# A change to a kernel

A Trainium2 kernel in Tile. Each change is traced through the code before it is run; then its result is given, and at the end why.

## The inputs

From the reference program:

~~~python
D_MODEL = 1024
BATCH = 1
SEQ = 512
DEPTH = 1
POOL_WINDOWS = (2, 4, 8, 16)
POOL_GROUPS = 4
POOL_GROUP_DIM = 128
POOL_WIDTH = POOL_GROUPS * POOL_GROUP_DIM
ATTN_HEADS = 8
ATTN_HEAD_DIM = 128
ATTN_WIDTH = ATTN_HEADS * ATTN_HEAD_DIM
KV_DIM = ATTN_HEAD_DIM
IDX_HEADS = 4
IDX_DIM = 64
TOPK_MAX = 256
Q_BLOCK = 128
N_BUCKETS = 32
MAX_DISTANCE = 128
N_MEM = 256
MEM_HEADS = 4
MEM_HEAD_DIM = 128
MEM_WIDTH = MEM_HEADS * MEM_HEAD_DIM
D_FF = -(-8 * D_MODEL // (3 * 256)) * 256
EPS = 1e-6
IN_SPLITS = (POOL_WIDTH, ATTN_WIDTH, KV_DIM, KV_DIM, IDX_HEADS * IDX_DIM, IDX_DIM, IDX_HEADS, D_MODEL, D_MODEL)
IN_WIDTH = sum(IN_SPLITS)
DEPTH_2 = 2
HEAD_DIM = 64
ATTN_WIDTH_2 = D_MODEL
N_Q_HEADS = ATTN_WIDTH_2 // HEAD_DIM
N_KV_HEADS = N_Q_HEADS // 4
Q_PER_KV = N_Q_HEADS // N_KV_HEADS
KV_WIDTH = N_KV_HEADS * HEAD_DIM
WINDOW = 128
ATTN_BLOCK = 128
D_INNER = D_MODEL
SSM_HEAD_DIM = 64
N_SSM_HEADS = D_INNER // SSM_HEAD_DIM
N_SSM_GROUPS = 2
D_STATE = 128
def setup_inputs(seed=0):
    out = dict(first_inputs(seed))
    for name, value in second_inputs(seed + 1).items():
        if name != "x":
            out[name + "_2"] = value
    return out
def setup_inputs(seed=0):
    import zlib
    import numpy as np
    out = dict(_drawn_inputs(seed))
    spreads = {}
    factors = {'norm_mix_post': 3.158,
     'pool_scale': 2.955,
     'norm_mem_pre': 3.69,
     'norm_mem_post': 3.562,
     'norm_ffn_pre': 3.335,
     'norm_ffn_post': 4.828,
     'conv_b_2': 7.653,
     'd_skip_2': 3.964,
     'ssm_norm_w_2': 24.552,
     'sinks_2': 4.912}
    for name, (base, spread) in spreads.items():
        noise = np.random.default_rng([zlib.crc32(name.encode()), seed]).standard_normal(out[name].shape)
        drawn = base * np.exp(spread * noise) if base else spread * noise
        out[name] = __import__('jax').numpy.asarray(drawn.astype(out[name].dtype))
    for name, factor in factors.items():
        out[name] = (out[name] * factor).astype(out[name].dtype)
    return out
~~~

## The kernel

This version passes the check below. Parts that the changes do not touch are left out, as marked.

~~~python
import math
from contextlib import ExitStack
import numpy as np
import concourse.bass as bass
from concourse import mybir
F32 = mybir.dt.float32
F32R = mybir.dt.float32r
AF = mybir.ActivationFunctionType
ALU = mybir.AluOpType
P = 128
S = 512
D = 1024
KD = D // P
NEG = -1.0e30
D_FF = 2816
KF = D_FF // P
ALPHA = 4.0 ** 0.25
TAIL = {"mix": 4, "mem": 8, "ffn": 2, "l0": 3, "l1": 3}
SLOPES = [2.0 ** (-0.5 * h) for h in range(1, 17)]
VEC = {}
def _vec_layout():
    off = 0
# ... lines 23 to 33 left out
NVEC = _vec_layout()
class Unit:
    def __init__(self, tiles):
        self.tiles = tiles
    def __getitem__(self, idx):
        c = idx[1]
        o = c.start // S
        return self.tiles[o][:, c.start - o * S : c.stop - o * S]
class Kern:
    SLOTS = {"G": 34, "R": 34, "acc": 2, "sq": 2, "ht": 2, "rs": 2}
    HALVES = (slice(0, 256), slice(256, 512))
    def __init__(self, ctx, tc, aps, taps=None):
        self.ctx, self.tc, self.nc, self.a = ctx, tc, tc.nc, aps
        self.taps = taps or {}
        pool = lambda name, **kw: ctx.enter_context(tc.tile_pool(name=name, **kw))
        self.cp = pool("const", bufs=1)
        self.wp = pool("wts", bufs=3)
        self.rp = pool("acts", bufs=1)
        self.sp = pool("small", bufs=1)
        self.pp = pool("psum", bufs=1, space=bass.MemoryType.PSUM)
        self.dp = pool("scratch", bufs=1, space=bass.MemoryType.DRAM)
        self.n = 0
    def nm(self, s):
        self.n += 1
        return f"{s}_{self.n}"
    def f(self, tag, dt=F32):
        return self.rp.tile([P, S], dt, tag=tag, bufs=self.SLOTS[tag], name=self.nm(tag))
    def r(self, tag):
        return self.f(tag, F32R)
    def s(self, tag, shape, bufs=1, dt=F32):
        return self.sp.tile(list(shape), dt, tag=tag, bufs=bufs, name=self.nm(tag))
    def ps(self, tag="mm"):
        return self.pp.tile([P, S], F32, tag=tag, bufs={"mm": 4, "lg": 2, "tr": 2}[tag], name=self.nm("ps" + tag))
    def col(self, name, j):
        off, n = VEC[name]
        return self.vec[:, off + j : off + j + 1]
    def tap(self, name, tiles):
        if name in self.taps:
            for k, t in enumerate(tiles):
                self.nc.sync.dma_start(self.taps[name][k], t)
    def weights(self, src, n=1024, pool=False):
        nc = self.nc
        raw = self.wp.tile([P, 1024], F32, tag="wraw", bufs=3, name=self.nm("wraw"))
        nc.sync.dma_start(raw[:, :n], src)
        hi = self.wp.tile([P, 1024], F32R, tag="whi", bufs=3, name=self.nm("whi"))
        lo = self.wp.tile([P, 1024], F32R, tag="wlo", bufs=3, name=self.nm("wlo"))
        nc.scalar.copy(hi[:, :n], raw[:, :n])
        eng = nc.gpsimd if pool else nc.vector
        for o in range(0, n, 512):
            c = slice(o, min(o + 512, n))
            eng.tensor_tensor(lo[:, c], raw[:, c], hi[:, c].bitcast(F32), ALU.subtract)
        return hi, lo
    def held(self, src, tag, n=1024):
        nc = self.nc
        raw = self.wp.tile([P, 1024], F32, tag="wraw", bufs=3, name=self.nm("wraw"))
        nc.sync.dma_start(raw[:, :n], src)
        his, los = [], []
        for o in range(0, n, S):
            w = min(S, n - o)
            hi, lo = self.r(tag), self.r(tag)
            self.split(raw[:, o : o + w], hi[:, :w], lo[:, :w])
            his.append(hi)
            los.append(lo)
        return Unit(his), Unit(los)
    def split(self, src, hi, lo, scale=None):
        nc = self.nc
        if scale is None:
            nc.scalar.copy(hi, src)
            nc.vector.tensor_tensor(lo, src, hi.bitcast(F32), ALU.subtract)
        else:
            nc.scalar.activation(hi, src, AF.Copy, scale=scale)
            nc.vector.scalar_tensor_tensor(lo, src, scale, hi.bitcast(F32), ALU.mult, ALU.subtract)
    def pair(self, src, tag, scale=None, w=S):
        hi, lo = self.r(tag), self.r(tag)
        self.split(src[:, :w], hi[:, :w], lo[:, :w], scale)
        return hi, lo
    def mm3(self, out, w, xs, m=P, start=True, stop=True, woff=0):
        nc = self.nc
        whi, wlo = w
        n = len(xs)
        for k, (xh, xl) in enumerate(xs):
            c = slice(woff + k * m, woff + (k + 1) * m)
            nc.tensor.matmul(out, whi[:, c], xh, start=start and k == 0, stop=False)
            nc.tensor.matmul(out, whi[:, c], xl, start=False, stop=False)
        for k, (xh, xl) in enumerate(xs):
            c = slice(woff + k * m, woff + (k + 1) * m)
            nc.tensor.matmul(out, wlo[:, c], xh, start=False, stop=stop and k == n - 1)
    def proj(self, src, xs, n=1024, m=P, cols=slice(0, S), w=None):
        w = w or self.weights(src, n)
        pt = self.ps()
        xs = [(a[:, cols], b[:, cols]) for a, b in xs]
        o = pt[:m, : xs[0][0].shape[1]]
        self.mm3(o, w, xs, m)
        return o
    def sumsq(self, src, acc, first, eng=None):
        nc = self.nc
        if first:
            self.last_sq = nc.scalar.activation(acc, src, AF.Square)
        else:
            t = self.f("sq")[:, : acc.shape[1]]
            self.last_sq = nc.scalar.activation(t, src, AF.Square)
            (eng or nc.gpsimd).tensor_tensor(acc, acc, t, ALU.add)
    def rstd(self, rs, acc, eps, scale=1.0):
        nc = self.nc
        pt = self.ps("tr")[:, : acc.shape[1]]
        nc.tensor.matmul(pt, self.ones, acc, start=True, stop=True)
        self.inv_sqrt(rs, pt, acc, eps, scale)
    def inv_sqrt(self, rs, src, u, eps, scale=1.0):
        nc = self.nc
        nc.vector.tensor_scalar(u, src, scale, eps, ALU.mult, ALU.add)
        if self.last_sq is None:
            nc.scalar.activation(rs, src, AF.Ln, bias=self.epst[eps], scale=scale)
        else:
            with self.tc.issue_after(self.last_sq.ins):
                nc.scalar.preload_act_table_set("natural_log_exp_and_others")
            with self.tc.issue_after(nc.cur_bb.bb.instructions[-1]):
                nc.scalar.activation(rs, src, AF.Ln, bias=self.epst[eps], scale=scale)
        nc.scalar.activation(rs, rs, AF.Exp, scale=-0.5)
        y = self.f("sq")[:, : rs.shape[1]]
        nc.scalar.activation(y, rs, AF.Square)
        nc.vector.scalar_tensor_tensor(y, y, -0.5, u, ALU.mult, ALU.mult)
        nc.vector.scalar_tensor_tensor(rs, y, 1.5, rs, ALU.add, ALU.mult)
    def pre_norm(self, gname, h):
        nc = self.nc
        acc, rs = self.f("acc"), self.f("rs")
        def half(c):
            for k in range(KD):
                self.sumsq(self.x[k][:, c], acc[:, c], k == 0, nc.vector)
            self.rstd(rs[:, c], acc[:, c], 1e-6)
            yield 1
            for k in range(KD):
                t = self.f("ht")[:, c]
                nc.vector.scalar_tensor_tensor(t, self.x[k][:, c], self.col(gname, k), rs[:, c], ALU.mult, ALU.mult)
                self.split(t, h[k][0][:, c], h[k][1][:, c])
                yield 1
        return half
    def pairs(self, tag, n=KD):
        return [(self.r(tag), self.r(tag)) for _ in range(n)]
    def pre_scale(self, gname, h):
        nc = self.nc
        acc, rs = self.f("acc"), self.f("G")
        def each(k, c, x):
            g = self.col(gname, k)
            hi, lo = (t[:, c] for t in h[k])
            nc.scalar.activation(hi, x, AF.Copy, scale=g)
            nc.vector.scalar_tensor_tensor(lo, x, g, hi.bitcast(F32), ALU.mult, ALU.subtract)
            self.sumsq(x, acc[:, c], k == 0)
        return each, lambda c: self.rstd(rs[:, c], acc[:, c], 1e-6), rs
    def pump(self, n=99):
        for _ in range(n):
            if next(self.pending, None) is None:
                break
    def tail(self, load, mm, use, chain, n, hold=False):
        full = slice(0, S)
        for j in range(KD - n):
            use(j, full, mm(j, load(j), full))
        a, b = self.HALVES
        ws = {}
        for j in range(KD - n, KD):
            ws[j] = load(j)
            use(j, a, mm(j, ws[j], a))
        if not hold:
            ws[KD - n] = load(KD - n)
        self.pending = chain(a)
        self.pump(1)
        for j in range(KD - n, KD):
            pt = mm(j, ws[j], b)
            if j < KD - 1 and not hold:
                ws[j + 1] = load(j + 1)
            use(j, b, pt)
            self.pump(-(-KD // n))
        self.pump()
        self.pending = chain(b)
        self.pump(1)
    def post_norm(self, load, mm, n, gname, eps, otag, src, each, end=None, hold=False):
        nc = self.nc
        acc, rs = self.f("acc"), self.f("rs")
        os_ = [self.f(otag) for _ in range(KD)]
        def use(j, c, pt):
            nc.scalar.activation(os_[j][:, c], pt, AF.Copy, scale=self.col(gname, j))
            self.sumsq(pt, acc[:, c], j == 0)
        def chain(c):
            self.rstd(rs[:, c], acc[:, c], eps)
            yield 1
            for k in range(KD):
                t, x = os_[k][:, c], src(k, c)
                nc.vector.tensor_tensor(t, t, rs[:, c], ALU.mult)
                nc.vector.tensor_tensor(x, x, t, ALU.add)
                each(k, c, x)
                if k < KD - 1:
                    yield 1
            if end is not None:
                end(c)
            yield 1
        self.tail(load, mm, use, chain, n, hold)
    def load_x(self):
        xs = []
        for k in range(KD):
            t = self.f("G")
            self.nc.sync.dma_start(t, self.a["xT"][k])
            xs.append(t)
        return xs
    def load(self, name, shape, eng=None):
        t = self.cp.tile(list(shape), F32, tag=name, name=name)
        (eng or self.nc.scalar).dma_start(t, self.a[name])
        return t
    def consts(self):
        nc, a = self.nc, self.a
        self.last_sq = None
        nc.scalar.preload_act_table_set("natural_log_exp_and_others")
        self.vec = self.load("vecs", [P, NVEC])
        self.ones = self.cp.tile([P, P], F32, tag="ones", name="ones")
        nc.vector.memset(self.ones, 1.0 / D)
        self.epst = {}
        for i, v in enumerate((1e-6, 4e-6, 1e-5, 4e-5)):
            t = self.cp.tile([P, 1], F32, tag=f"eps{i}", name=f"eps{i}")
            nc.vector.memset(t, v)
            self.epst[v] = t
    def consts2(self):
        eng = self.nc.sync
        self.ident = self.load("ident", [P, P], eng)
        self.cmask = self.load("cmask", [P, P], eng)
        self.invc = self.load("invc", [P, 64], eng)
    def bias_tables(self):
        nc, a = self.nc, self.a
        tab = self.load("table", [32, 8])
        self.tv = self.dp.tile([8, P, 640], F32, tag="ts", name="ts")
        for c in (0, 320):
            oh = self.f("G")[:32, :320]
            nc.scalar.dma_start(oh, a["onehot"][:, c : c + 320])
            pt = self.ps("tr")
            nc.tensor.matmul(pt[:8, :320], tab, oh, start=True, stop=True)
            v = self.f("G")[:8, :320]
            nc.vector.tensor_copy(v, pt[:8, :320])
            nc.scalar.dma_start(self.tv[:, :, c : c + 320], v.unsqueeze(1).broadcast_to([8, P, 320]))
    def toeplitz(self, h):
        t = self.f("G")
        sap = self.tv[:, :, :]
        self.nc.scalar.dma_start(t, bass.AP(tensor=sap.tensor, offset=sap.offset + 127 + 640 * P * h, ap=[[639, P], [1, S]]))
        return t
    def topk_scores(self, i, qi, ki, wtok):
        nc = self.nc
        N = (i + 1) * P
# ... lines 277 to 281 left out
            pt = self.ps("lg")
# ... lines 283 to 293 left out
    def topk_mask(self, score):
        nc = self.nc
        N = score.shape[1]
# ... lines 297 to 307 left out
        nc.vector.tensor_scalar(m, score, thr, None, ALU.is_gt, ALU.add, accum_out=cnt)
# ... lines 309 to 315 left out
        return m
    def softmax_rows(self, pt, bias, pr, sink=None):
        nc = self.nc
        st = self.s("st", (P, 5), 8)
        mx, nm, sm, rc, es = (st[:, j : j + 1] for j in range(5))
        if bias is not None:
            nc.vector.tensor_tensor_reduce(pr, pt, bias, 1.0, -3.0e38 if sink is None else sink, ALU.add, ALU.max, mx)
            src = pr
        else:
            nc.vector.tensor_reduce(mx, pt, mybir.AxisListType.X, ALU.max)
            src = pt
        nc.vector.tensor_scalar(nm, mx, -1.0, None, ALU.mult)
        nc.scalar.activation(pr, src, AF.Exp, bias=nm, accum_out=sm)
        if sink is not None:
            nc.scalar.activation(es, sink, AF.Exp, bias=nm)
            nc.vector.tensor_tensor(sm, sm, es, ALU.add)
        nc.vector.reciprocal(rc, sm)
        nc.vector.tensor_scalar(pr, pr, rc, None, ALU.mult)
    def mixer(self):
        nc, a = self.nc, self.a
        h = self.h
        W = iter(range(32))
        unit = lambda: self.proj(a["w_in"][next(W)], h)
# ... lines 339 to 344 left out
        pt = first[0][0]
        kh, kl = self.r("R"), self.r("R")
# ... lines 347 to 352 left out
        ptw = self.ps("tr")
# ... lines 354 to 362 left out
        def pool_out(g):
            pt = self.ps()
            self.mm3(pt, pwt, [pooled[g]], woff=g * P)
            t = self.f("ht")
            nc.scalar.activation(t, pt, AF.Copy, scale=self.col("pool_scale", g))
            mixed.append(self.pair(t, "R"))
# ... lines 369 to 391 left out
        pt = unit()
# ... lines 393 to 395 left out
        ptv = self.ps("tr")
# ... lines 397 to 413 left out
        def logits(hd):
            tb = self.toeplitz(hd)
            prs = []
            for i in range(4):
                N = (i + 1) * P
                pt = self.ps("lg")[:, :N]
                q = slice(i * P, N)
                qh, ql = qs[hd]
                for n, (l, r) in enumerate(((qh, k[0]), (qh, k[1]), (ql, k[0]))):
                    nc.tensor.matmul(pt, l[:, q], r[:, :N], start=n == 0, stop=n == 2)
                pr = self.f("G")[:, :N]
                nc.gpsimd.tensor_tensor(pr, tb[:, 384 - P * i :], self.cmask if i == 0 else masks[i], ALU.add)
                self.softmax_rows(pt, pr, pr)
                prs.append(pr)
            return prs
        def values(hd, prs):
            pos = self.ps("mm")
            for kt in range(4):
                n = S - kt * P
                ptt = self.ps("tr")
                for i in range(kt, 4):
                    nc.tensor.transpose(ptt[:, (i - kt) * P : (i - kt + 1) * P], prs[i][:, kt * P : (kt + 1) * P], self.ident)
                th, tl = self.r("ht")[:, :n], self.r("sq")[:, :n]
                self.split(ptt[:, :n], th, tl)
                ks = slice(kt * P, (kt + 1) * P)
                o = pos[:, kt * P :]
                nc.tensor.matmul(o, v[0][:, ks], th, start=kt == 0, stop=False, skip_group_check=True)
                nc.tensor.matmul(o, v[0][:, ks], tl, start=False, stop=False, skip_group_check=True)
                nc.tensor.matmul(o, v[1][:, ks], th, start=False, stop=kt == 3, skip_group_check=True)
            return self.pair(pos, "R")
        att, prs = [], None
        for hd in range(9):
            nxt = logits(hd) if hd < 8 else None
            if hd < 8:
                pg = unit()
                t = self.f("R")
                nc.scalar.activation(t, pg, AF.Tanh, scale=0.5)
                ga.append(t)
            if prs is not None:
                att.append(values(hd - 1, prs))
            prs = nxt
        merged = []
        for j in range(8):
            pb = self.proj(a["w_proj_attn"][j], att)
            t = self.f("sq")
            nc.vector.scalar_tensor_tensor(t, ga[j], 1.0, pb, ALU.add, ALU.mult)
            nc.vector.tensor_tensor(t, t, mrg[j], ALU.add)
            merged.append(self.pair(t, "G"))
        self.h = self.pairs("R")
        each, end, self.rs = self.pre_scale("norm_mem_pre", self.h)
        def load(j):
            w = self.weights(a["w_out"][j]) if j < KD - TAIL["mix"] else self.held(a["w_out"][j], "GR"[j % 2])
            if j == 6:
                self.x = self.load_x()
            return w
        self.post_norm(load, lambda j, w, c: self.proj(None, merged, cols=c, w=w),
                       TAIL["mix"], "norm_mix_post", 4e-6, "R", lambda k, c: self.x[k][:, c], each, end, True)
        self.tap("x_mix", self.x)
    def mem_kv(self):
        nc, a = self.nc, self.a
        self.spill = self.dp.tile([8, P, S], F32, tag="spill", name="spill")
        acc, rs = self.f("acc")[:, :256], self.f("rs")[:, :256]
        ms, m, pks = [], [], []
        def load_mem(j):
            t = self.f("R")
            nc.sync.dma_start(t, a["memT"][j])
            ms.extend((t[:, :256], t[:, 256:]))
        def square(k):
            t = self.f("R")[:, :256]
            nc.gpsimd.tensor_tensor(t if k else acc, ms[k], ms[k], ALU.mult)
            if k:
                nc.gpsimd.tensor_tensor(acc, acc, t, ALU.add)
        def raw(src):
            t = self.wp.tile([P, 1024], F32, tag="wraw", bufs=3, name=self.nm("wraw"))
            nc.sync.dma_start(t, src)
            return t
        A, B = self.HALVES
# ... lines 491 to 507 left out
        for j in range(4):
# ... lines 509 to 513 left out
            for k in range(KD):
                nc.tensor.matmul(pt, wk[j][:, k * P : k * P + P], mg[k], start=k == 0, stop=k == 7)
        self.h = self.pairs("G")
        norm = self.pre_norm("norm_mix_pre", self.h)
        self.pending = norm(A)
        self.pump()
        self.rstd(rs, acc, 1e-6)
        rt = self.s("rt", (P, 2))
        pr = self.ps("tr")
        for t in range(2):
            nc.tensor.matmul(pr[:, t : t + 1], acc[:, t * P : (t + 1) * P], self.ones[:, :1], start=True, stop=True)
        self.inv_sqrt(rt, pr[:, :2], self.s("ru", (P, 2)), 1e-6)
        def key(j):
            t = self.f("ht")[:, :256]
            nc.vector.scalar_tensor_tensor(t, pks[j], P ** -0.5, rs, ALU.mult, ALU.mult)
            k = self.r("R")
            self.split(t, k[:, :256], k[:, 256:])
            nc.scalar.dma_start(self.spill[j], k.bitcast(F32))
        pts = [self.ps("lg") for _ in range(2)]
        for c in range(4):
            w = raw(a["w_v_mem"][c])
# ... lines 535 to 538 left out
            if c == 0:
                self.pending = norm(B)
                self.pump(1)
        for j in range(4):
            key(j)
        for t in range(2):
            hi, lo = self.r("R"), self.r("R")
            r = rt[:, t : t + 1]
            nc.scalar.activation(hi, pts[t], AF.Copy, scale=r)
            nc.vector.scalar_tensor_tensor(lo, pts[t], r, hi.bitcast(F32), ALU.mult, ALU.subtract)
            nc.scalar.dma_start(self.spill[4 + 2 * t], hi.bitcast(F32))
            nc.scalar.dma_start(self.spill[5 + 2 * t], lo.bitcast(F32))
    def memory(self):
        nc, a = self.nc, self.a
        h = self.h
        q = self.pairs("G", 4)
        ws = {}
        for c in self.HALVES:
            for j in range(4):
                t = self.f("ht")[:, c]
                if c.start == 0:
                    ws[j] = self.weights(a["w_q_mem"][j]) if j < 3 else self.held(a["w_q_mem"][j], "G")
                nc.vector.tensor_tensor(t, self.proj(None, h, cols=c, w=ws[j]), self.rs[:, c], ALU.mult)
                self.split(t, q[j][0][:, c], q[j][1][:, c])
                if c.start == 0:
                    self.pump(2)
            self.pump()
            if c.start == 0:
                kv = [self.r("G") for _ in range(8)]
                for i in range(8):
                    nc.sync.dma_start(kv[i].bitcast(F32), self.spill[i])
        self.mk = [(t[:, :256], t[:, 256:]) for t in kv[:4]]
        self.mv = [kv[4:6], kv[6:8]]
        def logits(hd):
            kh, kl = self.mk[hd]
            qh, ql = q[hd]
            prs = []
            for i in range(4):
                pt = self.ps("lg")[:, :256]
                qq = slice(i * P, (i + 1) * P)
                for n, (l, r) in enumerate(((qh, kh), (qh, kl), (ql, kh))):
                    nc.tensor.matmul(pt, l[:, qq], r[:, :256], start=n == 0, stop=n == 2)
                pr = self.f("R")[:, :256]
                self.softmax_rows(pt, None, pr)
                prs.append(pr)
            return prs
        def values(hd, prs):
            pos = self.ps("mm")
            for kt in range(2):
                ptt = self.ps("tr")
                for i in range(4):
                    nc.tensor.transpose(ptt[:, i * P : (i + 1) * P], prs[i][:, kt * P : (kt + 1) * P], self.ident)
                th, tl = self.r("ht"), self.r("sq")
                self.split(ptt, th, tl)
                vh, vl = (t[:, hd * P : (hd + 1) * P] for t in self.mv[kt])
                nc.tensor.matmul(pos, vh, th, start=kt == 0, stop=False)
                nc.tensor.matmul(pos, vh, tl, start=False, stop=False)
                nc.tensor.matmul(pos, vl, th, start=False, stop=kt == 1)
            return self.pair(pos, "R")
        att, prs = [], None
        for hd in range(5):
            nxt = logits(hd) if hd < 4 else None
            if prs is not None:
                att.append(values(hd - 1, prs))
            prs = nxt
        self.h = self.pairs("G")
        scale, end, self.rs = self.pre_scale("norm_ffn_pre", self.h)
        self.xd = self.dp.tile([KD, P, S], F32, tag="xd", name="xd")
        def each(k, c, x):
            scale(k, c, x)
            nc.scalar.dma_start(self.xd[k][:, c], x)
        self.post_norm(lambda j: self.weights(a["w_o_mem"][j], 512), lambda j, w, c: self.proj(None, att, cols=c, w=w),
                       TAIL["mem"], "norm_mem_post", 1e-6, "R", lambda k, c: self.x[k][:, c], each, end)
        self.tap("x_mem", self.x)
    def ffn(self):
        nc, a = self.nc, self.a
        h = self.h
        hid = []
        ws = {}
        def unit(name, fb, c):
            if c.stop - c.start == S:
                return self.proj(a[name][fb], h)
            if c.start == 0:
                ws[name, fb] = self.weights(a[name][fb]) if len(ws) < 3 else self.held(a[name][fb], "R")
            return self.proj(None, h, cols=c, w=ws[name, fb])
        def hidden(fb, c):
            hi, lo = (t[:, c] for t in hid[fb])
            rs = self.rs[:, c]
            pg = unit("w_gate", fb, c)
            g = self.f("ht")[:, c]
            nc.vector.tensor_tensor(g, pg, rs, ALU.mult)
            t = self.f("sq")[:, c]
            nc.scalar.activation(t, g, AF.Tanh, scale=0.5)
            nc.vector.scalar_tensor_tensor(g, t, 1.0, g, ALU.add, ALU.mult)
            pu = unit("w_up", fb, c)
            y = self.f("sq")[:, c]
            nc.vector.tensor_tensor(y, pu, rs, ALU.mult)
            nc.vector.tensor_tensor(y, y, g, ALU.mult)
            self.split(y, hi, lo, 0.5)
        hid += self.pairs("R", 2)
        for c in self.HALVES:
            for fb in range(2):
                hidden(fb, c)
                if c.start == 0:
                    self.pump(4)
            self.pump()
        for fb in range(2, KF):
            hid += self.pairs("R" if fb < 17 else "G", 1)
            hidden(fb, slice(0, S))
        def load(j):
            return [self.weights(a["w_down"][j][:, c * P : min(c + 8, KF) * P], min(8, KF - c) * P) for c in (0, 8, 16)]
        def mm(j, w, cols):
            pt = self.ps()[:, : cols.stop - cols.start]
            for i, c in enumerate((0, 8, 16)):
                self.mm3(pt, w[i], [(x[:, cols], y[:, cols]) for x, y in hid[c : c + 8]], start=i == 0, stop=i == 2)
            return pt
        def src(k, c):
            t = self.s("w256", (P, 256), 11)
            nc.scalar.dma_start(t, self.xd[k][:, c])
            return t
        self.h = self.pairs("G")
        self.post_norm(load, mm, TAIL["ffn"], "norm_ffn_post", 1e-6, "G", src,
                       lambda k, c, t: self.split(t, self.h[k][0][:, c], self.h[k][1][:, c]))
    def l2_consts(self):
        nc, a = self.nc, self.a
        self.tril = self.load("tril", [P, P], nc.sync)
        self.dist = self.load("dist", [P, 256], nc.sync)
        self.sinks = self.load("sinks", [P, 32], nc.sync)
        self.small = self.load("small16", [16, 4], nc.sync)
        sel = self.load("sel", [48, 16], nc.sync)
        self.sel = self.cp.tile([48, 16], F32R, tag="selr", name="selr")
        nc.vector.tensor_copy(self.sel, sel)
    def hybrid(self, L):
        nc, a = self.nc, self.a
        W = a["w_in2"][L]
        h = self.h
        e16 = lambda: self.f("G")[:16, :]
        xr, e, uu, sm, dtf, acs, seg = (e16() for _ in range(7))
        nc.scalar.dma_start(seg, a["segs"])
        cw0, _ = VEC[f"conv_w{L}"]
        cwh = self.s("cwh", (P, 60))
        nc.vector.tensor_scalar(cwh, self.vec[:, cw0 : cw0 + 60], 0.5, None, ALU.mult)
        def conv_part(y, j, c, pt, before=None):
            cw = lambda w: cwh[:, w * 12 + j : w * 12 + j + 1]
            n = pt.shape[1]
            z = y[:, c]
            nc.scalar.activation(z, pt, AF.Identity, scale=cw(3), bias=cwh[:, 48 + j : 49 + j])
            for s in (1, 2, 3):
                nc.vector.scalar_tensor_tensor(z[:, s:], pt[:, : n - s], cw(3 - s), z[:, s:], ALU.mult, ALU.add)
                if before is not None:
                    m = before.shape[1]
                    nc.vector.scalar_tensor_tensor(z[:, :s], before[:, m - s :], cw(3 - s), z[:, :s], ALU.mult, ALU.add)
        def conv_end(y, o, c):
            th = self.f("sq")[:, c]
            nc.scalar.activation(th, y[:, c], AF.Tanh)
            nc.vector.scalar_tensor_tensor(o[:, c], th, 1.0, y[:, c], ALU.add, ALU.mult)
        def conv(j, tag):
            c = slice(0, S)
            y, o = self.f("ht"), self.f(tag)
            conv_part(y, j, c, self.proj(W[4 + j], h))
            conv_end(y, o, c)
            return o
        BC = [self.f("R") for _ in range(4)]
# ... lines 702 to 716 left out
        nc.scalar.activation(e, e, AF.Exp, scale=-1.0)
# ... lines 718 to 729 left out
        ahl = self.s("ahl", (48, S), dt=F32R)
        nc.vector.memset(ahl.bitcast(F32), 0.0)
        self.split(acs, ahl[0:16, :], ahl[32:48, :])
        B, C = BC[:2], BC[2:]
        ptd = self.ps("tr")
# ... lines 735 to 741 left out
        pl = self.ps("tr")
# ... lines 743 to 752 left out
            pt = self.ps("lg")
# ... lines 754 to 763 left out
            ptb = self.ps("tr")
# ... lines 765 to 778 left out
                ptx = self.ps("tr")
# ... lines 780 to 788 left out
                pst = self.ps("lg")
# ... lines 790 to 803 left out
        def decay(j):
# ... lines 805 to 808 left out
                pb = self.ps("lg")
# ... lines 810 to 819 left out
            return dfs, ee
        def heads(j, ws, ee):
            g = j // 4
            pyd = self.ps("tr")
# ... lines 824 to 829 left out
            pyo = self.ps("tr")
# ... lines 831 to 838 left out
        def gated_norm(g, acc):
            rs = self.f("rs")
            self.rstd(rs, acc, 4e-5, 2.0)
            for i in range(4 * g, 4 * g + 4):
                t = self.f("ht")
                nc.vector.scalar_tensor_tensor(t, xs[i], self.col(f"ssm_norm{L}", i), rs, ALU.mult, ALU.mult)
                cat[8 + i] = self.pair(t, "R")
        cat = [None] * 16
        acc = None
        ws = decay(0)
# ... lines 849 to 867 left out
        kt = []
# ... lines 869 to 877 left out
        pv = [self.ps("mm") for _ in range(2)]
# ... lines 879 to 890 left out
        for v, pt in zip(vs, pv):
            nc.scalar.copy(v, pt)
        gated_norm(1, acc)
        def scores(t, q):
# ... lines 895 to 909 left out
                    bank = self.ps("lg")
# ... lines 911 to 927 left out
            return prs
        def transposed(prs):
            pts = []
            for half in range(2):
                ptt = self.ps("tr")
# ... lines 933 to 943 left out
            return pts
        def values(j, pts):
            pos = self.ps("mm")
            for kb in range(4):
                for e_ in range(2):
                    pt = pts[e_][kb // 2]
                    pt = pt[:, 256 * (kb % 2) : min(256 * (kb % 2) + 256, pt.shape[1])]
                    c = 256 * (kb % 2) + 64 * (2 * (j // 4) + e_)
                    nc.tensor.matmul(pos[64 * e_ : 64 * e_ + 64, kb * P : kb * P + pt.shape[1]], vs[kb // 2][:, c : c + 64], pt,
                                     start=kb == 0, stop=kb == 3, skip_group_check=True)
            return pos
        def queries(j):
            pt = self.proj(W[16 + j], h)
            qs = [self.r("G") for _ in range(2)]
            for t, r, o in zip(qs, (top, bot), (bot, top)):
                self.split(pt[r], t[r], t[o])
            return qs
        q = queries(0)
        gate, pts = {}, {}
        prs = None
# ... lines 964 to 984 left out
        acc, acc2, rs = self.f("acc"), self.f("acc"), self.f("rs")
        vs = [self.f("G") for _ in range(KD)]
        if L == 0:
            self.h = self.pairs("G")
        def load(j):
            return [self.weights(a["w_out2"][L][j][:, i * 1024 : i * 1024 + 1024]) for i in range(2)]
        def mm(j, w, c):
            pt = self.ps()[:, : c.stop - c.start]
            for i in range(2):
                xs_ = [(cat[q][0][:, c], cat[q][1][:, c]) for q in order[8 * i : 8 * i + 8]]
                self.mm3(pt, w[i], xs_, start=i == 0, stop=i == 1)
            return pt
        def use(j, c, pt):
            v = vs[j][:, c]
            nc.vector.scalar_tensor_tensor(v, h[j][0][:, c].bitcast(F32), ALPHA, pt, ALU.mult, ALU.add)
            nc.vector.scalar_tensor_tensor(v, h[j][1][:, c].bitcast(F32), ALPHA, v, ALU.mult, ALU.add)
            if j == 0:
                nc.gpsimd.tensor_copy(acc[:, c], v)
            else:
                nc.gpsimd.tensor_tensor(acc[:, c], acc[:, c], v, ALU.add)
            self.sumsq(v, acc2[:, c], j == 0)
        def chain(c):
            pm, pq = self.ps("lg")[:, :256], self.ps("tr")[:, :256]
            nc.tensor.matmul(pm, self.ones, acc[:, c], start=True, stop=True)
            nc.tensor.matmul(pq, self.ones, acc2[:, c], start=True, stop=True)
            r, var = rs[:, c], acc2[:, c]
            nc.scalar.activation(acc[:, c], pm, AF.Square)
            nc.vector.tensor_tensor(var, pq, acc[:, c], ALU.subtract)
            nc.vector.tensor_scalar(var, var, 0.0, None, ALU.max)
            self.inv_sqrt(r, var, acc[:, c], 1e-5)
            yield 1
            for k in range(KD):
                v = vs[k][:, c]
                b = self.col(f"ln_b{L}", k)
                nc.vector.tensor_tensor(v, v, pm, ALU.subtract)
                nc.vector.scalar_tensor_tensor(v, v, self.col(f"ln_g{L}", k), r, ALU.mult, ALU.mult)
                if L == 0:
                    hi, lo = (t[:, c] for t in self.h[k])
                    nc.scalar.activation(hi, v, AF.Identity, bias=b)
                    nc.vector.scalar_tensor_tensor(lo, v, b, hi.bitcast(F32), ALU.add, ALU.subtract)
                else:
                    nc.scalar.activation(v, v, AF.Identity, bias=b)
                    nc.scalar.dma_start(a["out"][k][:, c], v)
                yield 1
        self.tail(load, mm, use, chain, TAIL[f"l{L}"])
def build(tc, aps, taps=None, stop=None):
    with ExitStack() as ctx:
        ctx.enter_context(tc.manual_schedule(engines={mybir.EngineType.SP}))
        k = Kern(ctx, tc, aps, taps)
        k.consts()
        k.mem_kv()
        for name, fn in (("mixer", k.mixer), ("l2c", k.l2_consts), ("memory", k.memory), ("ffn", k.ffn),
                         ("l0", lambda: k.hybrid(0)), ("l1", lambda: k.hybrid(1))):
            fn()
            if stop == name:
                break
        k.pump()
def _units(w):
    K, M = w.shape
    return np.ascontiguousarray(
        w.reshape(K // P, P, M // P, P).transpose(2, 1, 0, 3).reshape(M // P, P, K))
def _rows(w, n):
    K, M = w.shape
    return np.ascontiguousarray(
        w.reshape(K // P // n, n, P, M).transpose(0, 2, 1, 3).reshape(K // P // n, P, n * M))
# ... lines 1050 to 1075 left out
def layout(inp):
    A = {k: np.asarray(v) for k, v in inp.items()}
    o = {}
    o["xT"] = np.ascontiguousarray(A["x"][0].T.reshape(KD, P, S))
    o["memT"] = np.ascontiguousarray(
        A["mem"][0].T.reshape(4, 2, P, 256).transpose(0, 2, 1, 3).reshape(4, P, S))
    w = A["w_in"]
    pool, q, k, v, qi, ki, wi, gp, ga = np.split(w, np.cumsum([512, 1024, 128, 128, 256, 64, 4, 1024]), axis=1)
    o["w_idx"] = _rows(np.concatenate([ki, wi], axis=1), KD)[0]
    o["w_in"] = _units(np.concatenate([qi, pool, k, v, q, gp, ga], axis=1))
    o["pool_w"] = np.ascontiguousarray(A["pool_w"].transpose(1, 0, 2).reshape(P, 512))
    o["w_proj_pool"] = _units(A["w_proj_pool"])
    o["w_proj_attn"] = _units(A["w_proj_attn"])
    o["w_out"] = _units(A["w_out"])
    o["table"] = A["rel_bias_table"]
    o["w_q_mem"] = _units(A["w_q_mem"])
    o["w_k_mem"] = _units(A["w_kv_mem"][:, :512])
    o["w_v_mem"] = _rows(A["w_kv_mem"][:, 512:], 2)
    o["w_o_mem"] = _units(A["w_o_mem"])
    o["w_gate"] = _units(A["w_gate_up"][:, :D_FF])
    o["w_up"] = _units(A["w_gate_up"][:, D_FF:])
    o["w_down"] = _units(A["w_down"])
    perm = np.concatenate(
        [np.arange(64) + 64 * ((2 * gp_ + e) * 4 + j) for gp_ in range(2) for j in range(4) for e in range(2)])
    w2, wdt, wo2 = [], [], []
    for l in range(2):
        w = A["w_in_2"][l]
        q, k, v, za, zs, xbc, dt = np.split(w, np.cumsum([1024, 256, 256, 1024, 1024, 1536]), axis=1)
        w2.append(np.concatenate([_units(k), _rows(v, 4), _units(xbc), _units(q[:, perm]), _units(zs), _units(za[:, perm])]))
        wdt.append(_rows(dt, KD)[0])
        wo = A["w_out_2"][l]
        wo2.append(_units(np.concatenate([wo[1024:], wo[:1024][perm]], axis=0)))
    o["w_in2"] = np.stack(w2)
    o["w_dt"] = np.stack(wdt)
    o["w_out2"] = np.stack(wo2)
    vecs = []
    cols = lambda z: z.reshape(-1, P).T
    for n in ("norm_mix_pre", "norm_mix_post", "norm_mem_pre", "norm_mem_kv", "norm_mem_post", "norm_ffn_pre",
              "norm_ffn_post", "pool_scale"):
# ... lines 1115 to 1123 left out
def kernel(**inputs):
# ... lines 1125 to 1129 left out
    aps = {n: nc.dram_tensor(n, a.shape, mybir.dt.from_np(a.dtype), kind="ExternalInput").ap() for n, a in arrays.items()}
    aps["out"] = nc.dram_tensor("out", (KD, P, S), F32, kind="ExternalOutput").ap()
# ... lines 1132 to 1137 left out
~~~

## The check

Each version is built for the chip and then run in the instruction-level simulator with its race detector on. The run must end, and the outputs must be finite and agree with the reference within bounds. A version can fail by a data race, a semaphore race, a deadlock, NaN or inf, wrong values, a read of memory that it has not written, or a refusal by the build. The simulator fills memory that was never written with NaN and refuses most reads of bytes that still belong to an earlier tile. Tile gives a tile its slot at its first write; tiles of one tag take their slots in the order in which the code first writes them, while other ready work may be reordered; a deadlock over slots is found when the kernel is built.

## Change 1, to the kernel above

~~~diff
--- before.py
+++ after.py
@@ -205,7 +205,7 @@
         self.pump()
         self.pending = chain(b)
         self.pump(1)
-    def post_norm(self, load, mm, n, gname, eps, otag, src, each, end=None, hold=False):
+    def post_norm(self, gname, eps, otag, src, each, end=None):
         nc = self.nc
         acc, rs = self.f("acc"), self.f("rs")
         os_ = [self.f(otag) for _ in range(KD)]
@@ -225,7 +225,7 @@
             if end is not None:
                 end(c)
             yield 1
-        self.tail(load, mm, use, chain, n, hold)
+        return use, chain
     def load_x(self):
         xs = []
         for k in range(KD):
@@ -466,8 +466,8 @@
             if j == 6:
                 self.x = self.load_x()
             return w
-        self.post_norm(load, lambda j, w, c: self.proj(None, merged, cols=c, w=w),
-                       TAIL["mix"], "norm_mix_post", 4e-6, "R", lambda k, c: self.x[k][:, c], each, end, True)
+        use, chain = self.post_norm("norm_mix_post", 4e-6, "R", lambda k, c: self.x[k][:, c], each, end)
+        self.tail(load, lambda j, w, c: self.proj(None, merged, cols=c, w=w), use, chain, TAIL["mix"], True)
         self.tap("x_mix", self.x)
     def mem_kv(self):
         nc, a = self.nc, self.a
@@ -551,64 +551,99 @@
     def memory(self):
         nc, a = self.nc, self.a
         h = self.h
-        q = self.pairs("G", 4)
-        ws = {}
-        for c in self.HALVES:
-            for j in range(4):
-                t = self.f("ht")[:, c]
-                if c.start == 0:
-                    ws[j] = self.weights(a["w_q_mem"][j]) if j < 3 else self.held(a["w_q_mem"][j], "G")
-                nc.vector.tensor_tensor(t, self.proj(None, h, cols=c, w=ws[j]), self.rs[:, c], ALU.mult)
-                self.split(t, q[j][0][:, c], q[j][1][:, c])
-                if c.start == 0:
-                    self.pump(2)
-            self.pump()
-            if c.start == 0:
-                kv = [self.r("G") for _ in range(8)]
-                for i in range(8):
-                    nc.sync.dma_start(kv[i].bitcast(F32), self.spill[i])
-        self.mk = [(t[:, :256], t[:, 256:]) for t in kv[:4]]
-        self.mv = [kv[4:6], kv[6:8]]
-        def logits(hd):
-            kh, kl = self.mk[hd]
+        A, B = self.HALVES
+        q, att = self.pairs("G", 4), self.pairs("R", 4)
+        ws = [self.weights(a["w_q_mem"][j]) for j in range(3)]
+        kv = [self.r("G") for _ in range(8)]
+        for i in range(8):
+            nc.sync.dma_start(kv[i].bitcast(F32), self.spill[i])
+        ws.append(self.held(a["w_q_mem"][3], "G"))
+        mk = [(t[:, :256], t[:, 256:]) for t in kv[:4]]
+        mv = [kv[4:6], kv[6:8]]
+        def query(j, c):
+            t = self.f("ht")[:, c]
+            nc.vector.tensor_tensor(t, self.proj(None, h, cols=c, w=ws[j]), self.rs[:, c], ALU.mult)
+            self.split(t, q[j][0][:, c], q[j][1][:, c])
+        def logits(hd, c):
+            kh, kl = mk[hd]
             qh, ql = q[hd]
-            prs = []
-            for i in range(4):
-                pt = self.ps("lg")[:, :256]
-                qq = slice(i * P, (i + 1) * P)
+            bank = self.ps("lg")
+            for i in range(2):
+                qq = slice(c.start + i * P, c.start + i * P + P)
                 for n, (l, r) in enumerate(((qh, kh), (qh, kl), (ql, kh))):
-                    nc.tensor.matmul(pt, l[:, qq], r[:, :256], start=n == 0, stop=n == 2)
-                pr = self.f("R")[:, :256]
-                self.softmax_rows(pt, None, pr)
-                prs.append(pr)
-            return prs
-        def values(hd, prs):
-            pos = self.ps("mm")
+                    nc.tensor.matmul(bank[:, 256 * i : 256 * i + 256], l[:, qq], r[:, :256], start=n == 0, stop=n == 2)
+            st = self.s("st4", (P, 20), 2)
+            mx, nm, sm, rc = (st[:, 2 * i : 2 * i + 2] for i in range(4))
+            pr = self.f("R")
+            nc.vector.tensor_reduce(mx, bank.rearrange("p (b k) -> p b k", b=2), mybir.AxisListType.X, ALU.max)
+            nc.vector.tensor_scalar(nm, mx, -1.0, None, ALU.mult)
+            parts = [pr[:, 256 * i : 256 * i + 256] for i in range(2)]
+            for i, p in enumerate(parts):
+                nc.scalar.activation(p, bank[:, 256 * i : 256 * i + 256], AF.Exp, bias=nm[:, i : i + 1], accum_out=sm[:, i : i + 1])
+            nc.vector.reciprocal(rc, sm)
+            for i, p in enumerate(parts):
+                nc.vector.tensor_scalar(p, p, rc[:, i : i + 1], None, ALU.mult)
+            return parts
+        def values(hd, c, prs):
+            ptt = self.ps("tr")
             for kt in range(2):
-                ptt = self.ps("tr")
-                for i in range(4):
-                    nc.tensor.transpose(ptt[:, i * P : (i + 1) * P], prs[i][:, kt * P : (kt + 1) * P], self.ident)
-                th, tl = self.r("ht"), self.r("sq")
-                self.split(ptt, th, tl)
-                vh, vl = (t[:, hd * P : (hd + 1) * P] for t in self.mv[kt])
-                nc.tensor.matmul(pos, vh, th, start=kt == 0, stop=False)
-                nc.tensor.matmul(pos, vh, tl, start=False, stop=False)
-                nc.tensor.matmul(pos, vl, th, start=False, stop=kt == 1)
-            return self.pair(pos, "R")
-        att, prs = [], None
-        for hd in range(5):
-            nxt = logits(hd) if hd < 4 else None
-            if prs is not None:
-                att.append(values(hd - 1, prs))
-            prs = nxt
+                for i in range(2):
+                    nc.tensor.transpose(ptt[:, (2 * kt + i) * P : (2 * kt + i + 1) * P], prs[i][:, kt * P : (kt + 1) * P], self.ident)
+            th, tl = self.r("ht"), self.r("sq")
+            self.split(ptt, th, tl)
+            pos = self.ps("mm")[:, :256]
+            for kt in range(2):
+                k = slice(256 * kt, 256 * kt + 256)
+                vh, vl = (t[:, hd * P : (hd + 1) * P] for t in mv[kt])
+                nc.tensor.matmul(pos, vh, th[:, k], start=kt == 0, stop=False)
+                nc.tensor.matmul(pos, vh, tl[:, k], start=False, stop=False)
+                nc.tensor.matmul(pos, vl, th[:, k], start=False, stop=kt == 1)
+            self.split(pos, att[hd][0][:, c], att[hd][1][:, c])
         self.h = self.pairs("G")
         scale, end, self.rs = self.pre_scale("norm_ffn_pre", self.h)
         self.xd = self.dp.tile([KD, P, S], F32, tag="xd", name="xd")
         def each(k, c, x):
             scale(k, c, x)
             nc.scalar.dma_start(self.xd[k][:, c], x)
-        self.post_norm(lambda j: self.weights(a["w_o_mem"][j], 512), lambda j, w, c: self.proj(None, att, cols=c, w=w),
-                       TAIL["mem"], "norm_mem_post", 1e-6, "R", lambda k, c: self.x[k][:, c], each, end)
+        def out(j, c):
+            o = self.ps()[:, :256]
+            self.mm3(o, wo[j // 2], [(x[:, c], y[:, c]) for x, y in att], woff=512 * (j % 2))
+            use(j, c, o)
+        use, chain = self.post_norm("norm_mem_post", 1e-6, "R", lambda k, c: self.x[k][:, c], each, end)
+        pa, pb = [], []
+        for j in range(4):
+            query(j, A)
+            pa.append(logits(j, A))
+            self.pump(2)
+        self.pump()
+        wo = [self.held(a["w_o_mem"][0], "G")]
+        query(0, B)
+        values(0, A, pa[0])
+        values(1, A, pa[1])
+        query(1, B)
+        values(2, A, pa[2])
+        values(3, A, pa[3])
+        wo.append(self.held(a["w_o_mem"][1], "G"))
+        for j in range(8):
+            if j in (2, 4):
+                wo.append(self.held(a["w_o_mem"][j // 2 + 1], "R"))
+            out(j, A)
+            if j in (1, 4):
+                pb.append(logits(j // 4, B))
+        self.pending = chain(A)
+        self.pump(1)
+        for j in (2, 3):
+            query(j, B)
+            pb.append(logits(j, B))
+            self.pump(2)
+        for j in range(4):
+            values(j, B, pb[j])
+            self.pump(1)
+        self.pump()
+        for j in range(8):
+            out(j, B)
+        self.pending = chain(B)
+        self.pump(1)
         self.tap("x_mem", self.x)
     def ffn(self):
         nc, a = self.nc, self.a
@@ -657,8 +692,9 @@
             nc.scalar.dma_start(t, self.xd[k][:, c])
             return t
         self.h = self.pairs("G")
-        self.post_norm(load, mm, TAIL["ffn"], "norm_ffn_post", 1e-6, "G", src,
-                       lambda k, c, t: self.split(t, self.h[k][0][:, c], self.h[k][1][:, c]))
+        use, chain = self.post_norm("norm_ffn_post", 1e-6, "G", src,
+                                    lambda k, c, t: self.split(t, self.h[k][0][:, c], self.h[k][1][:, c]))
+        self.tail(load, mm, use, chain, TAIL["ffn"])
     def l2_consts(self):
         nc, a = self.nc, self.a
         self.tril = self.load("tril", [P, P], nc.sync)
@@ -1091,7 +1127,7 @@
     o["w_q_mem"] = _units(A["w_q_mem"])
     o["w_k_mem"] = _units(A["w_kv_mem"][:, :512])
     o["w_v_mem"] = _rows(A["w_kv_mem"][:, 512:], 2)
-    o["w_o_mem"] = _units(A["w_o_mem"])
+    o["w_o_mem"] = np.ascontiguousarray(_units(A["w_o_mem"]).reshape(4, 2, P, S).transpose(0, 2, 1, 3).reshape(4, P, 2 * S))
     o["w_gate"] = _units(A["w_gate_up"][:, :D_FF])
     o["w_up"] = _units(A["w_gate_up"][:, D_FF:])
     o["w_down"] = _units(A["w_down"])
~~~

### Trace

1. The diff in order.
- `post_norm` loses `load, mm, n, hold` and returns `use, chain`; the tiles `acc`, `rs` and eight `os_` are as before.
- `mixer` calls `self.tail(..., TAIL["mix"], True)` itself.
- `memory` is rewritten: `q` (8 G), `att` (8 R), `ws` (three weight-ring entries plus one held in G), `kv` (8 G) loaded up front, half-width `query`, `logits`, `values`, `out`, a new `st4` tile, two logits groups in one `lg` bank, and `wo` held as four units (two in G, two in R).
- `ffn` calls `self.tail` itself.
- `layout` packs `w_o_mem` as (4, P, 1024).

2. `post_norm` and `tail`. `tail(self, load, mm, use, chain, n, hold=False)` receives load, the lambda, use, chain, 4, True in `mixer`, and the default False in `ffn`. All three callers match the new signature. The order in which `use` and `chain` first write their tiles is unchanged in these two places.

3. Layout of `w_o_mem`. `_units` of a 512 x 1024 matrix gives (8, 128, 512). The reshape to (4, 2, P, 512), transpose and reshape put unit 2i in columns 0:512 and unit 2i+1 in 512:1024 of row block i. `held` splits 1024 columns into two tiles, and `Unit.__getitem__` picks tile `c.start // S`. For j = 3, `woff=512` and k = 0..3 give starts 512, 640, 768, 896, all in tile 1. Each slice stays inside one tile, so the indices are right.

4. Logits bank. `bank` is [128, 512] fp32, exactly one bank. Group i = 0 runs three matmuls on columns 0:256, then group i = 1 starts on 256:512. Does the second start spoil the first? The Trainium skill's PSUM page says `first_mm` clears bits over the whole bank and not data. Group 0 is complete by then, and TensorE matmuls complete in order, so its sums stay. The reduce reads [128, 2, 256] into mx [128, 2]; nm, sm and rc are columns 2:4, 4:6 and 6:8 of a 20-wide tile. Every byte read is written first. `st4` costs 80 bytes a buffer, twice, before padding, but `hybrid` already uses this tag with this shape, so there is no growth.

5. Values. `ptt` columns for kt = 0 are 0:256 and for kt = 1 are 256:512; each `th[:, k]` is the matching slice. `pos` accumulates six matmuls in one group and is split into `att[hd]` at half `c`. Shapes agree.

6. Reach of the mixer's pending chain. `chain(b)` has rstd pumped once, then eight yields. The loop pumps 2 x 4 = 8, and `self.pump()` finishes the chain. Query A needs `self.rs[:, A]`, produced by `end(A)` in the mixer's tail. Closed.

7. G slots, limit 34 (`"G": 34`, unedited). At entry the mixer's `merged` is dead after its last projection, as are its held weights. Live from before: `self.x`, 8 tiles (`t = self.f("G")` in `load_x`), and `self.rs`, 1 tile (`self.f("G")` in `pre_scale`). `self.h` is in R here, from `self.pairs("R")`.
- `kv`: 8, making 17.
- `held(w_q_mem[3], "G")`: n = 1024, two trips, hi and lo each, 4 tiles, making 21.
- `query(0..3, A)` first writes all of `q`: 8, making 29.
- `wo = [self.held(a["w_o_mem"][0], "G")]`: 4, making 33.
- `wo.append(self.held(a["w_o_mem"][1], "G"))`: 4 more, making 37.

8. Can three of the 33 be freed before that last hold? The remaining readers are as follows.
- `kv`: `logits(.., B)` and `values(.., B)`, all later in the code.
- `ws[3]`: `query(3, B)`, after `chain(A)` is set pending.
- `self.rs`: `query(2, B)` and `query(3, B)`, reached through `query`. The name needs care: `scale, end, self.rs = self.pre_scale(...)` runs before any `query` call, and `query` looks up `self.rs` when called. That rebinding is a second problem, taken up in step 10.
- `q`: `logits(.., B)`.
- `x`: `chain(A)` and `chain(B)`.
- `wo[0]`: `out(0, A)`, `out(1, A)`, `out(0, B)` and `out(1, B)`.

9. Correction to step 7 from the rebinding: if no query reads the old `rs`, that tile's last access is its production in the mixer's chain, so it can free. The live set before the second hold is then 32, two slots are free, and four are needed. The excess is still two. Could the scheduler run the B work ahead to free `ws[3]`, `q` or `kv`? `query(2, B)` takes an `mm` PSUM tile through `proj`, and its first write comes after that of `out(2, A)` in the same tag. `out(2, A)` reads `wo[1]`, whose tiles have no slots. `values(.., B)` also needs `mm` tiles behind it. The cycle closes: `wo[1]` waits for a G release, every such release needs an instruction after `out(2, A)`, and `out(2, A)` waits for `wo[1]`.

10. The rebinding itself. `self.h` is saved in local `h`, but `rs` has no local copy. `query(0, A)` therefore reads the new `rs` tile, which `end` fills only in `chain(A)`, later in program order. In program order this is a read of an unwritten tile. Does it come before the slot cycle? Tile gives a slot at first write, and here the first access is a read by `nc.vector.tensor_tensor(t, ..., self.rs[:, c], ALU.mult)` in `query(0, A)`. The definition `def query` precedes the rebinding, but all calls follow it, since the loop `for j in range(4): query(j, A)` comes after the `post_norm` call. The mixer's rstd values are never applied to the A queries.

11. R slots, limit 34. The mixer's h is 16 and is read by `query(3, B)`. `att` adds 8, `wo[2]` adds 4, and two `os_` tiles before j = 2 with more after add up to five by `out(4, A)`; `wo[3]` adds 4 and `pb[0]` adds 1. The sum is 16 + 8 + 4 + 4 + 5 + 1 = 38, above 34. `query(3, B)` sits behind in `mm` order, so R closes a cycle too. Later `chain(A)` also asks for `self.h` G pairs while `kv` and `q` are live.

12. Ranking. Two certain faults stand. The read of the unwritten `rs` tile comes first in program order: it is the first multiply in `memory`, and that tile has no slot when the read is traced. The slot cycles in G and R are found only when slots are scheduled, after the whole program is traced. If the builder accepts the early read, scheduling ends in a deadlock during the build, before the simulator could report unwritten bytes. If the builder rejects a read of a tile with no write, the failure would be the read; the printed lines do not settle that. The slot counts do not depend on that behaviour and exceed the limits on every schedule, so a deadlock at build is the forecast, with the unwritten read as the main alternative.

Verdict before the run: it deadlocks (chance of passing: 2 in 100).

### Result

The version deadlocked.

~~~text
DeadlockException: Deadlock detected!
Tile ahl_2362_12396 (needed by I-12397, InstMemset from kernel.py::767) is waiting for a slot of tag 'ahl' of pool 'small' (bufs=1); all of that tag's slots are held by ahl_1600_8299.
Tile cwh_2296_11940 (needed by I-11941, InstTensorScalarPtr from kernel.py::716) is waiting for a slot of tag 'cwh' of pool 'small' (bufs=1); all of that tag's slots are held by cwh_1526_7827.
Tile R_997_4461 (needed by I-4463, InstTensorTensor from kernel.py::102) is waiting for a slot of tag 'R' of pool 'acts' (bufs=34); all of that tag's slots are held by R_751_3326, R_752_3327, R_753_3328, R_754_3329, R_755_3330, R_756_3331, R_757_3332, R_758_3333, R_759_3334, R_760_3335, R_761_3336, R_762_3337, R_763_3338, R_764_3339, R_765_3340, R_766_3341, R_863_3888, R_864_3889, R_865_3890, R_866_3891, R_867_3892, R_868_3893, R_869_3894, R_870_3895, R_913_3964, R_914_3965, R_915_3966, R_916_3967, R_985_4406, R_987_4416, R_988_4417, R_989_4420, R_990_4421, R_996_4460.
Tile wraw_1114_5289 (needed by I-5290, InstDMACopy from kernel.py::77) is waiting for a slot of tag 'wraw' of pool 'wts' (bufs=3); all of that tag's slots are held by wraw_1083_5048, wraw_1089_5085, wraw_995_4458.
Tile whi_1084_5050 (needed by I-5052, InstTensorCopy from kernel.py::80) is waiting for a slot of tag 'whi' of pool 'wts' (bufs=3); all of that tag's slots are held by whi_1070_4946, whi_1076_4983, whi_878_3912.
If the tiles on a line above must be live at the same time, raise bufs= for their tag or give some of them another tag.
  line 1168, in kernel: with tile.TileContext(nc) as tc:
~~~

## Trying a fix

Step 11 found this R cycle. R_997, the first low tile of wo[3], is the 35th: sixteen h (751-766), eight att (863-870), four os_ (913-916), R_985 (pb[0]), wo[2] (987-990) and R_996 hold 34. Step 10's rebinding of self.rs is mended too.

~~~diff
--- before.py
+++ after.py
@@ -553,5 +553,5 @@
         h = self.h
         A, B = self.HALVES
-        q, att = self.pairs("G", 4), self.pairs("R", 4)
+        q, att, rs = self.pairs("G", 4), self.pairs("R", 4), self.rs
         ws = [self.weights(a["w_q_mem"][j]) for j in range(3)]
         kv = [self.r("G") for _ in range(8)]
@@ -563,5 +563,5 @@
         def query(j, c):
             t = self.f("ht")[:, c]
-            nc.vector.tensor_tensor(t, self.proj(None, h, cols=c, w=ws[j]), self.rs[:, c], ALU.mult)
+            nc.vector.tensor_tensor(t, self.proj(None, h, cols=c, w=ws[j]), rs[:, c], ALU.mult)
             self.split(t, q[j][0][:, c], q[j][1][:, c])
         def logits(hd, c):
@@ -624,4 +624,6 @@
         values(2, A, pa[2])
         values(3, A, pa[3])
+        query(2, B)
+        query(3, B)
         wo.append(self.held(a["w_o_mem"][1], "G"))
         for j in range(8):
@@ -634,5 +636,4 @@
         self.pump(1)
         for j in (2, 3):
-            query(j, B)
             pb.append(logits(j, B))
             self.pump(2)
~~~

With queries 2 and 3 of half B before the second hold, the sixteen h tiles, ws[3] and the old rs end there. R then needs at most 28: att 8, wo 8, os_ 8, pb 4. G peaks at exactly 34 when chain(A) writes h[6]; values(3, B) frees four mv tiles before h[7]. The local rs restores the mixer's factor. No tile is added, so space is unchanged; the remaining risk is a fault in code that never ran yet. Chance of passing: 88 in 100.

The patched version passed the check.

The run confirms that the four hunks together pass; none was tested alone, and it was not run on a chip. The patch cures the slot cycle for the check and, through the local `rs`, the early read. It gives up two query calls as filler between the steps of `chain(A)`; the `logits` and `values` calls stay there. Those two queries could also stand just before the `out` loop, untested.

## Why change 1 failed

The stated rule decides: slots of one tag are given at first write, in code order, and come back only after a tile's last use. A cycle closes when every release that the waiting tile needs is queued, in another tag, behind an instruction that needs that tile. Here `query(3, B)`, the last reader of the sixteen h tiles, takes its `mm` tile after `out(6, A)`, which reads `wo[3]`. Before the change, `memory` ran all queries of both halves before `post_norm`, and `w_o_mem` came through `self.weights`, so its units took no R slot.

On a chip. The build stops while the instructions are being ordered, so no program exists and nothing reaches a chip.

The trace in hindsight. Step 11 decided it: its reason, `query(3, B)` behind in `mm` order, holds, and its 38 is the demand at `out(4, A)`. The build stopped earlier, since `wo[3]` needs 37.

Step 9, "every such release needs an instruction after `out(2, A)`", is false. `logits(0, B)` needs neither `wo[1]` nor an `mm` tile, and it ends the use of `q[0]` (2) and `kv[0]` (1). "The excess is still two" and "The cycle closes" are therefore false for G: 32 + 4 - 3 = 33 fits 34. The held `os_[2]` and `os_[3]` show that `out(2, A)` and `out(3, A)` got their `wo[1]`. Step 12's counts that "exceed the limits on every schedule" hold for R only.

Step 6 closed the `self.rs` read wrongly; step 10 corrected it. The message does not report that fault.

To carry over. When held weights move into a tag whose old tiles are still read by later work, count the slots at each first write and check whether the releasing reads queue, in another tag, behind an instruction that needs those weights. Before calling a tag full, subtract the tiles that independent ready work can free.
